# A change to a kernel

A Trainium2 kernel in raw Bass. Each change is traced through the code before it is run; then its result is given, and at the end why.

## The inputs

From the reference program:

~~~python
D_MODEL = 1024
BATCH = 1
SEQ = 2048
DEPTH = 1
N_MIXERS = 2
N_DIFF_LAYERS = (DEPTH + N_MIXERS - 1) // N_MIXERS
N_RET_LAYERS = DEPTH // N_MIXERS
DIFF_HEADS = 8
DIFF_HEAD_DIM = D_MODEL // DIFF_HEADS // 2
DIFF_V_DIM = 2 * DIFF_HEAD_DIM
Q_BLOCK = 128
NUM_BUCKETS = 32
MAX_EXACT = NUM_BUCKETS // 2
MAX_DISTANCE = 128
RET_HEADS = 4
RET_QK_DIM = D_MODEL
RET_HEAD_DK = RET_QK_DIM // RET_HEADS
RET_V_DIM = 2 * D_MODEL
RET_HEAD_DV = RET_V_DIM // RET_HEADS
RET_CHUNK = 128
RET_IN_DIM = 2 * RET_QK_DIM + 2 * RET_V_DIM
N_GROUPS = 4
EXPERTS_PER_GROUP = 8
N_EXPERTS = N_GROUPS * EXPERTS_PER_GROUP
TOP_K_INNER = 2
EXPERT_FF = D_MODEL // 2
ROW_BLOCK = 128
RMS_EPS = 1e-6
SUBLN_EPS = 1e-5
kernel_name = "hybrid_diffattn_retnet_hmoe"
_drawn_inputs = setup_inputs
def setup_inputs(seed: int = 0) -> dict:
    key = jax.random.key(seed)
    ks = jax.random.split(key, 20)
    def nrm(k, shape, scale):
        return jax.random.normal(k, shape, jnp.float32) * scale
    return {
        "x": nrm(ks[0], (BATCH, SEQ, D_MODEL), 1.0),
        "rel_bias_table": nrm(ks[1], (NUM_BUCKETS, DIFF_HEADS), 0.2),
        "norm_mix": 1.0 + nrm(ks[2], (DEPTH, D_MODEL), 0.01),
        "norm_ffn": 1.0 + nrm(ks[3], (DEPTH, D_MODEL), 0.01),
        "norm_final": 1.0 + nrm(ks[4], (D_MODEL,), 0.01),
        "diff_w_in": nrm(ks[5], (N_DIFF_LAYERS, D_MODEL, 3 * D_MODEL), D_MODEL ** -0.5),
        "diff_lambda_qk": nrm(ks[6], (N_DIFF_LAYERS, 4, DIFF_HEAD_DIM), 0.1),
        "diff_subln": 1.0 + nrm(ks[7], (N_DIFF_LAYERS, DIFF_V_DIM), 0.01),
        "diff_w_out": nrm(ks[8], (N_DIFF_LAYERS, D_MODEL, D_MODEL), D_MODEL ** -0.5),
        "ret_w_in": nrm(ks[9], (N_RET_LAYERS, D_MODEL, RET_IN_DIM), D_MODEL ** -0.5),
        "ret_w_out": nrm(ks[10], (N_RET_LAYERS, RET_V_DIM, D_MODEL), RET_V_DIM ** -0.5),
        "moe_w_group": nrm(ks[11], (DEPTH, D_MODEL, N_GROUPS), D_MODEL ** -0.5),
        "moe_b_group": nrm(ks[12], (DEPTH, N_GROUPS), 0.01),
        "moe_w_expert": nrm(ks[13], (DEPTH, D_MODEL, N_EXPERTS), D_MODEL ** -0.5),
        "moe_b_expert": nrm(ks[14], (DEPTH, N_EXPERTS), 0.01),
        "moe_w_gate": nrm(ks[15], (DEPTH, N_EXPERTS, D_MODEL, EXPERT_FF), D_MODEL ** -0.5),
        "moe_w_up": nrm(ks[16], (DEPTH, N_EXPERTS, D_MODEL, EXPERT_FF), D_MODEL ** -0.5),
        "moe_w_down": nrm(ks[17], (DEPTH, N_EXPERTS, EXPERT_FF, D_MODEL), EXPERT_FF ** -0.5),
    }
def setup_inputs(seed=0):
    import zlib
    import numpy as np
    out = dict(_drawn_inputs(seed))
    spreads = {}
    factors = {'norm_mix': 3.012,
     'norm_ffn': 3.744,
     'norm_final': 5.755,
     'diff_subln': 3.761,
     'moe_b_group': 7.57,
     'moe_b_expert': 4.816}
    for name, (base, spread) in spreads.items():
        noise = np.random.default_rng([zlib.crc32(name.encode()), seed]).standard_normal(out[name].shape)
        drawn = base * np.exp(spread * noise) if base else spread * noise
        out[name] = jnp.asarray(drawn.astype(out[name].dtype))
    for name, factor in factors.items():
        out[name] = (out[name] * factor).astype(out[name].dtype)
    return out
~~~

## The kernel

This version passes the check below. Parts that the changes do not touch are left out, as marked.

~~~python
from contextlib import ExitStack
import concourse.bass as bass
from concourse import mybir
F32 = mybir.dt.float32
F32R = mybir.dt.float32r
I32 = mybir.dt.int32
U32 = mybir.dt.uint32
ALU = mybir.AluOpType
ACT = mybir.ActivationFunctionType
AX = mybir.AxisListType
P = 128
SEQ = 2048
D = 1024
TILES = SEQ // P
KC = D // P
HEADS = 8
# ... lines 17 to 21 left out
def gate(eng, sem, value, passed):
    eng.wait_ge(sem, value)
    eng.sem_inc(passed, 1)
# ... lines 25 to 27 left out
        for lanes in (slice(0, HALF), slice(HALF, P)):
# ... lines 29 to 31 left out
def project(nc, io, keep, scratch, sem):
# ... lines 33 to 39 left out
    with ExitStack() as ctx:
        def sb(name, shape, dt=F32):
            return ctx.enter_context(nc.sbuf_tensor(name, shape, dt))
# ... lines 43 to 48 left out
        xt, k0 = keep["xt"], keep["k0"]
# ... lines 50 to 68 left out
        passed = sem("passed")
# ... lines 70 to 233 left out
        def _(pe):
# ... lines 235 to 253 left out
            pe.wait_ge(squared, TILES + SQUARED0)
# ... lines 255 to 257 left out
            pe.wait_ge(hn_lo, TILES + 2)
            with pe.Fori(0, QKB // 2) as b2:
                for half in range(2):
                    pe.wait_ge(w_split, b2 * 2 + (half + 2))
                    for n in range(8):
                        if half == 0 and n == 2:
                            pe.wait_ge(z_set, 7)
                        pe.wait_ge(out_lo, b2 * 16 + (half * 8 + n + 1))
# ... lines 266 to 272 left out
            with pe.Fori(0, VB // 2) as b2:
                for half in range(2):
                    pe.wait_ge(w_split, b2 * 2 + (QKB + half + 2))
                    for n in range(TILES):
                        pe.wait_ge(out_lo, b2 * (2 * TILES) + (QK_FILLS + half * TILES + n + 1))
                        k = 0
                        for w, h in TERMS:
                            for c in range(KC):
                                mm = pe.matmul(ps[:, n % 8, 0:WB], h[:, c, n * P:(n + 1) * P], w[:, half, c, :],
# ... lines 282 to 287 stand in the diff
    WIDE = 1024
    QUADS = (FIRST_QUAD, 0, 3, 1)
# ... lines 290 to 292 left out
    quads = [(h, j) for h in range(HEADS) for j in QUADS]
# ... lines 294 to 302 left out
    NG, NR, NC, NU = len(quads), len(rows), len(pieces), len(units)
    first_piece = [min(c for c in range(NC) if pieces[c][0] == r) for r in range(NR)]
    last_piece = [max(c for c in range(NC) if pieces[c][0] == r) for r in range(NR)]
# ... lines 306 to 319 left out
    slot_of = {c: n for n, cs in slots.items() for c in cs}
    def ring(capacity):
        at, live, offsets, frees, freed = 0, [], [], [], -1
# ... lines 323 to 355 left out
    with ExitStack() as ctx:
        def sb(name, shape, dt=F32):
            return ctx.enter_context(nc.sbuf_tensor(name, shape, dt))
        k_st = (keep["k0"], sb("k_st", [P, 2, SEQ], F32R))
        v_st = sb("v_st", [P, 2, TILES, P])
        p0_ring = sb("p0_ring", [P, P0])
        p1_ring = keep["p1_ring"]
# ... lines 363 to 383 left out
        ident = keep["ident"]
        s = lambda name: sem("b_" + name)
        k_in, v_in, q_in = ([s(f"{n}{k}") for k in range(2)] for n in ("k_in", "v_in", "q_in"))
        scored, taken, peaked, raised = s("scored"), s("taken"), s("peaked"), s("raised")
        inverted, coefed, scaled, mixed = s("inverted"), s("coefed"), s("scaled"), s("mixed")
        turned, t_out, summed = s("turned"), s("t_out"), s("summed")
# ... lines 390 to 396 stand in the diff
            return p0_ring[:, p0_at[r] + k0:p0_at[r] + k1]
        def p1(r, k0, k1):
            return p1_ring[:, p1_at[r] + k0:p1_at[r] + k1]
        def load_k(eng, h):
            for hl in range(2):
                eng.dma_start(k_st[h % 2][hl * HALF:(hl + 1) * HALF].bitcast(F32),
                              scratch["qk"][HEADS + h, hl].rearrange("(m d) t -> d m t", m=2)).then_inc(k_in[h % 2], 16)
        def load_near(eng, h):
            eng.dma_start(near[:, h % 2, :], scratch["near"][h]).then_inc(k_in[h % 2], 16)
        def load_v(eng, h):
            eng.dma_start(v_st[:, h % 2], scratch["v"][h].rearrange("t p e -> p t e")).then_inc(v_in[h % 2], 16)
# ... lines 408 to 411 left out
        def _(sp):
# ... lines 413 to 419 left out
            sp.wait_ge(nil_set, 1)
            for dump in (scratch["h2"], scratch["x2"]):
                sp.dma_start(dump[SEQ:SEQ + P].rearrange("p (k d) -> p k d", k=4),
                             nil[:, :].unsqueeze(1).to_broadcast([P, 4, D // 4])).then_inc(nil_out, 16)
            for n in range(BEGIN, END):
# ... lines 425 to 428 left out
                for h in range(2, HEADS):
# ... lines 430 to 433 left out
                    if last_unit[4 * (h - 2) + 3] + V_LAG + 1 == n:
                        gate(sp, summed, last_unit[4 * (h - 2) + 3] + 1, passed)
                        load_v(sp, h)
                for g in range(NG):
                    if last_unit[g] + V_LAG + 4 == n:
                        h, j = quads[g]
# ... lines 440 to 449 stand in the diff
        @block.gpsimd
        def _(pool):
            pool.memset(nil[:, :], 0.0).then_inc(nil_set, 1)
            for r, (g, i) in enumerate(rows):
                w = (i + 1) * P
                pool.wait_ge(coefed, r + 1)
                pool.tensor_scalar(p1(r, 0, w), p1(r, 0, w), coef[:, r % 8, :], 0.0, ALU.mult, ALU.add).then_inc(scaled, 1)
                pool.wait_ge(scaled, r + 1)
                pool.tensor_tensor(p0(r, 0, w), p0(r, 0, w), p1(r, 0, w), ALU.add).then_inc(mixed, 1)
        @block.scalar
        def _(act):
            act.wait_ge(dotted, 2)
            nc.scalar.activation(edots[:, :], dots[:, :], ACT.Exp).then_inc(lam_set, 1)
            for n in range(BEGIN, END):
                if 0 <= n < NU:
# ... lines 465 to 468 left out
                    nc.scalar.activation(aT[:, n % A_RING, a0 * P:], ps_t[:, turn_of["T", n] % 2, a0 * P:],
                                         ACT.Copy).then_inc(t_out, 1)
                for g in range(NG):
                    if last_unit[g] + V_LAG == n:
# ... lines 473 to 475 left out
                        nc.scalar.activation(oT[:, :], ps_o[:, g % 2, :], ACT.Copy).then_inc(oT_set, 1)
# ... lines 477 to 482 left out
        def _(dve):
            dve.wait_ge(lq_in, 16)
            for k in range(2):
                nc.vector.tensor_tensor_reduce(lq[:, 2 * k, :], lq[:, 2 * k, :], lq[:, 2 * k + 1, :], 1.0, 0.0,
                                               ALU.mult, ALU.add, dots[:, k:k + 1]).then_inc(dotted, 1)
# ... lines 488 to 492 left out
            def take(c):
                r, m, k0, n = pieces[c]
# ... lines 495 to 554 left out
        def _(pe):
            def score(c):
                r, m, k0, n = pieces[c]
# ... lines 558 to 609 left out
            for n in range(BEGIN, END):
# ... lines 611 to 614 left out
                if 0 <= n - V_LAG < NU:
                    add_v(n - V_LAG)
# ... lines 617 to 628 stand in the diff
GS, DS = 4, 2
GC, DC = KC // GS, FC // DS
# ... lines 631 to 633 left out
def load_gate_up(sp, io, raw, gu_in, e, j):
    sp.dma_start(raw[:, j, :, 0, :], expert_rows(io["moe_w_gate"], e, j, GC)).then_inc(gu_in[j], 16)
    sp.dma_start(raw[:, j, :, 1, :], expert_rows(io["moe_w_up"], e, j, GC)).then_inc(gu_in[j], 16)
def mix_and_route(nc, io, keep, scratch, sem):
# ... lines 638 to 658 stand in the diff
        ss2, rt2, ri2 = sb("ss2", [P, 1]), sb("rt2", [P, 1]), sb("ri2", [P, 1])
        lg = sb("lg", [P, 8])
        le = sb("le", [P, EXPERTS])
        gm, gi = sb("gm", [P, 8]), sb("gi", [P, 8], U32)
        gf, g8 = sb("gf", [P, 1]), sb("g8", [P, 1])
        gmask = sb("gmask", [P, GROUPS_E])
# ... lines 665 to 671 left out
        before = sb("before", [P, EXPERTS])
# ... lines 673 to 675 left out
        tok_f, tokw = sb("tok_f", [P, 1]), sb("tokw", [P, 2, 2, 2], I32)
        x5, e5 = sb("x5", [P, 2, 5]), sb("e5", [P, 2, 5])
        e_sum, den = sb("e_sum", [P, 1]), sb("den", [P, 1])
        iota_e, iota_ef = sb("iota_e", [P, EXPERTS], I32), sb("iota_ef", [P, EXPERTS])
        iota_p, iota_pf = sb("iota_p", [P, 1], I32), sb("iota_pf", [P, 1])
        ones, tri = sb("ones", [P, P]), sb("tri", [P, P])
        lanes, empty = sb("lanes", [P, SLOTS // P], I32), sb("empty", [P, SLOTS // P, 2], I32)
# ... lines 683 to 685 left out
        cmp = sb("cmp", [P, EXPERTS])
        tabf, tabi = sb("tabf", [P, COLS]), sb("tabi", [P, COLS], I32)
        ps_a = ctx.enter_context(nc.psum_tensor("ps_a", [P, D], F32))
        ps_b = ctx.enter_context(nc.psum_tensor("ps_b", [P, D], F32))
        ps_c = ctx.enter_context(nc.psum_tensor("ps_c", [P, D], F32))
        ps_d = ctx.enter_context(nc.psum_tensor("ps_d", [P, 512], F32))
# ... lines 692 to 698 stand in the diff
        const_in, made, gain_in, gain_set, index_set = (
            s("const_in"), s("made"), s("gain_in"), s("gain_set"), s("index_set"))
        squared, summed, rooted, inverted, normed = (s(n) for n in ("squared", "summed", "rooted", "inverted", "normed"))
        turned, oT_hi_set, oT_lo_set, projected, x2_set = (s(n) for n in ("turned", "oT_hi", "oT_lo", "projected", "x2"))
# ... lines 703 to 708 left out
        empty_set, weighed, exped = s("empty"), s("weighed"), s("exped")
        gu_in = [sem(f"d_gu_in{j}") for j in range(GS)]
        d_in = [sem(f"d_d_in{j}") for j in range(DS)]
        passed = sem("passed")
# ... lines 713 to 716 left out
        def steps(eng, step, after_first=None, before_loop=None):
            for n in range(DEEP):
                step(n, n % 2, n)
                if n == 0 and after_first:
                    after_first()
            if before_loop:
                before_loop()
            pairs = (TILES - 1 - DEEP) // 2
            with eng.Fori(0, pairs) as it:
                for j in range(2):
                    step(it * 2 + (DEEP + j), (DEEP + j) % 2, DEEP)
            for n in range(DEEP + 2 * pairs, TILES + DEEP):
                step(n, n % 2, n)
        def has(at, lag):
            return 0 <= at - lag < TILES
        def uses(t, q):
            return t * 8 - 8 * q if q else t * 8
# ... lines 734 to 750 stand in the diff
                    t = n - 2
                    gate(sp, h2_set, t + 1, passed)
                    sp.dma_start(tile_of(scratch["x2"], t), x2[:, par, :]).then_inc(x2_out[par], 16)
                    sp.dma_start(tile_of(scratch["h2"], t), h2[:, par, :]).then_inc(h2_out[par], 16)
                if has(at, 0):
                    gate(sp, x2_out[par], uses(n, par) + OUT0, passed)
                    sp.dma_start(x2[:, par, :], x_rows[bass.ds(n, 1)].rearrange("o p d -> (o p) d")).then_inc(x_in[par], 16)
            steps(sp, step, before_loop=lambda: [load_gate_up(sp, io, keep["gu_raw"][:, 0], gu_in, 0, j) for j in range(GS)])
            gate(sp, projected, TILES + PROJECTED0, passed)
            for j in range(DS):
                sp.dma_start(keep["d_raw"][:, j, :, :], expert_rows(io["moe_w_down"], 0, j, DC)).then_inc(d_in[j], 16)
            for j in range(GS):
                load_gate_up(sp, io, keep["gu_raw"][:, 1], gu_in, 1, j)
            sp.wait_ge(tab_set, 1)
# ... lines 765 to 777 stand in the diff
            pool.wait_ge(made, 10)
            pool.affine_select(out=tri[:, :], in_=ones[:, :], compare_op=ALU.is_gt, fill=0.0, base=0,
                               pattern=[[1, P]], channel_multiplier=-1).then_inc(made, 1)
            pool.wait_ge(empty_set, 1)
            pool.dma_start(scratch["slots"].rearrange("(p n) o -> p (n o)", p=P),
                           empty[:, :, :].rearrange("p n o -> p (n o)")).then_inc(scattered[1], SCATTERED0)
            pool.wait_ge(scattered[1], SCATTERED0)
            def step(n, par, at):
# ... lines 786 to 793 left out
            steps(pool, step)
            pool.wait_ge(scattered[1], TILES * 16 + SCATTERED0)
            for k in range(2):
                pool.wait_ge(x2_out[k], 8 * TILES + OUT0)
                pool.wait_ge(h2_out[k], 8 * TILES + OUT0)
# ... lines 799 to 805 stand in the diff
                    act.wait_ge(x2_set, t + (1 + X2_0))
                    act.wait_ge(rooted2, t + ROOTED2_0)
                    nc.scalar.activation(sq2[:, :], x2[:, par, :], ACT.Square, accum_out=ss2[:, :]).then_inc(squared2, 1)
                    act.wait_ge(squared2, t + 1)
                    nc.scalar.activation(rt2[:, :], ss2[:, :], ACT.Sqrt, bias=eps6[:, 0:1], scale=1.0 / D).then_inc(rooted2, 1)
                if has(at, 0):
                    act.wait_ge(o_in[par], uses(n, par) + 16)
                    act.wait_ge(summed, n + SUMMED0)
# ... lines 814 to 819 stand in the diff
                    nc.scalar.activation(e5[:, q, :], x5[:, q, :], ACT.Exp).then_inc(exped, 1)
                if has(at, 0):
                    act.wait_ge(turned, n + (1 + TURNED0))
                    act.wait_ge(projected, n + (PROJECTED0 - 1))
                    nc.scalar.activation(oT_hi[:, par, :], ps_a[:, :], ACT.Copy, scale=sub_gs[:, 0:1]).then_inc(oT_hi_set, 1)
                if has(at, 2):
                    t = n - 2
# ... lines 827 to 839 stand in the diff
            dve.sem_inc(x2_set, X2_0)
            dve.sem_inc(both_set, BOTH0)
            dve.sem_inc(slot_set, SLOT0)
            dve.sem_inc(freed, FREED0)
            for k in range(2):
                dve.sem_inc(x2_out[k], OUT0)
# ... lines 846 to 859 stand in the diff
                    k[0] += 1
                    ins.then_inc(done, 1)
                    if alone:
                        gate(dve, done, first + k[0], passed)
# ... lines 864 to 866 left out
            def step(n, par, at):
                if has(at, 2):
# ... lines 869 to 871 left out
                    nc.vector.tensor_tensor(x2[:, par, :], ps_b[:, :], x2[:, par, :], ALU.add).then_inc(x2_set, 1)
# ... lines 873 to 876 left out
                    nc.vector.scalar_tensor_tensor(out=h2[:, par, :], in0=x2[:, par, :], scalar=ri2[:, 0:1],
                                                   in1=g2_row[:, :], op0=ALU.mult, op1=ALU.mult).then_inc(h2_set, 1)
                if has(at, 0):
                    dve.wait_ge(squared, n + 1)
                    nc.vector.tensor_reduce(ssh[:, :], sq[:, :].rearrange("p (h e) -> p h e", h=HEADS), AX.X,
                                            ALU.add).then_inc(summed, 1)
                    dve.wait_ge(rooted, n + 1)
                    nc.vector.reciprocal(rih[:, :], rth[:, :]).then_inc(inverted, 1)
                    dve.wait_ge(inverted, n + 1)
# ... lines 886 to 891 stand in the diff
                    place(n - 5, 1 - par)
                if has(at, 0):
                    dve.wait_ge(oT_hi_set, n + 1)
                    nc.vector.scalar_tensor_tensor(out=oT_lo[:, par, :], in0=ps_a[:, :], scalar=sub_gs[:, 0:1],
                                                   in1=oT_hi[:, par, :].bitcast(F32), op0=ALU.mult,
                                                   op1=ALU.subtract).then_inc(oT_lo_set, 1)
            def choose(t, q):
# ... lines 899 to 919 left out
                nc.vector.tensor_tensor(both[:, q, :], own[:, q, 0, :], own[:, q, 1, :], ALU.add).then_inc(both_set, 1)
            def place(t, q):
# ... lines 922 to 932 left out
                link(nc.vector.scalar_tensor_tensor(out=den[:, :], in0=e5[:, q, 4:5], scalar=1.0, in1=e_sum[:, :],
                                                    op0=ALU.add, op1=ALU.mult))
                dve.wait_ge(freed, t + FREED0)
                weight = tokw[:, q, :, 1].bitcast(F32)
                link(nc.vector.reciprocal(weight[:, 0:1], den[:, :]))
                link(nc.vector.tensor_tensor(weight[:, 1:2], weight[:, 0:1], e5[:, q, 4:5], ALU.mult))
# ... lines 939 to 951 stand in the diff
            link(nc.vector.tensor_scalar(nb_i[:, :], cnt_i[:, :], P.bit_length() - 1, None, ALU.logical_shift_right))
            link(nc.vector.tensor_scalar(nb[:, :], nb_i[:, :], 1.0, None, ALU.max))
            link(nc.vector.tensor_tensor_scan(upto[:, :], one_e[:, :], nb[:, :], 0.0, ALU.mult, ALU.add))
            link(nc.vector.tensor_tensor(start[:, :], upto[:, :], nb[:, :], ALU.subtract))
            nc.vector.tensor_copy(tabf[:, 4:5], upto[:, EXPERTS - 1:EXPERTS])
            nc.vector.tensor_scalar(tabf[:, 7:8], upto[:, EXPERTS - 1:EXPERTS], -2.0, None, ALU.add)
# ... lines 958 to 968 left out
            link(nc.vector.scalar_tensor_tensor(out=tabf[:, 1:2], in0=tabf[:, 0:1], scalar=float(SEQ), in1=tabf[:, 6:7],
                                                op0=ALU.mult, op1=ALU.add))
            link(nc.vector.tensor_copy(tabi[:, :], tabf[:, :]))
            nc.vector.tensor_scalar(tabi[:, 5:6], tabi[:, 0:1], 1, 1, ALU.bitwise_and, ALU.bitwise_xor).then_inc(tab_set, 1)
        def route_tensor(pe):
            pe.sem_inc(turned, TURNED0)
# ... lines 975 to 981 stand in the diff
                    pe.wait_ge(h2_set, t + 1)
                    pe.wait_ge(h2T_set, t + H2T0)
                    for c in range(KC):
                        mm = pe.transpose(ps_c[:, c * P:(c + 1) * P], h2[:, par, c * P:(c + 1) * P], ident[:, :])
                    mm.then_inc(turned2, 1)
            def route(n, at):
# ... lines 988 to 993 stand in the diff
                        mm = pe.matmul(ps_d[:, 0:ROUTES], h2T[:, c * P:(c + 1) * P], w_r[:, c, :], start=c == 0,
                                       stop=c == KC - 1)
                    mm.then_inc(routed, 1)
            def step(n, par, at):
                if has(at, 1):
                    t, q = n - 1, 1 - par
                    pe.wait_ge(oT_lo_set, t + (1 + OT_LO0))
                    pe.wait_ge(x2_set, t + X2_0)
# ... lines 1002 to 1007 stand in the diff
                            k += 1
                    mm.then_inc(projected, 1)
                if has(at, 0):
# ... lines 1011 to 1015 left out
                if at < TILES:
                    turn_h2(n, par, at)
                    route(n, at)
                else:
                    route(n, at)
# ... lines 1021 to 1034 stand in the diff
def run_experts(nc, io, keep, scratch, sem, routing):
    with ExitStack() as ctx:
        def sb(name, shape, dt=F32):
            return ctx.enter_context(nc.sbuf_tensor(name, shape, dt, align_bytes=64))
        ctx.enter_context(nc.sbuf_tensor("gu_place", [P, 2, GS, GC, 2, FF], F32))
# ... lines 1040 to 1042 left out
        ctx.enter_context(nc.sbuf_tensor("d_place", [P, DS, DC, D], F32))
# ... lines 1044 to 1060 left out
        s = lambda name: sem("d_" + name)
# ... lines 1062 to 1068 left out
        passed = sem("passed")
# ... lines 1070 to 1073 left out
        COL_EXPERT, COL_LIST, COL_NEXT, COL_FIRST, COL_BLOCKS, COL_HALF, COL_MOST = 0, 1, 2, 3, 4, 5, 7
# ... lines 1075 to 1142 left out
        def _(act):
            route_scalar(act)
            def gu_high(e, half, freed, slots):
                for j in slots:
# ... lines 1147 to 1149 left out
                    nc.scalar.activation(gu_hi[:, j * GC:(j + 1) * GC], raw(half, j), ACT.Copy).then_inc(gu_hi_set, 1)
            def d_high(e, freed):
                for j in range(DS):
# ... lines 1153 to 1155 left out
                    nc.scalar.activation(d_hi[:, j * DC:(j + 1) * DC, :], d_raw[:, j], ACT.Copy).then_inc(d_hi_set, 1)
            def x_high(b):
                act.wait_ge(x_turned, b + (1 + X_TURNED0))
                nc.scalar.activation(xT_hi[:, :], ps_x[:, :], ACT.Copy).then_inc(x_hi_set, 1)
            def take_y(k):
                act.wait_ge(d_used, k * DS + D_USED0)
                act.wait_ge(held, k * 2 + 7)
                nc.scalar.activation(y_sb[:, :], ps_y[:, :], ACT.Copy, scale=lists[:, 0, 1:2].bitcast(F32)).then_inc(y_taken, 1)
            def iteration(b, first):
                e = look(act, b, COL_EXPERT, 0, EXPERTS - 1)
                more = look(act, b, COL_NEXT, 0, 1)
                half = look(act, b, COL_HALF, 0, 1)
# ... lines 1168 to 1178 left out
                        d_high(e, b * DS + (D_USED0 - DS))
                act.wait_ge(h_turned, b + 1)
# ... lines 1181 to 1186 stand in the diff
            with act.Fori(1, n) as b:
                iteration(b, False)
            take_y(n)
        @block.vector
        def _(dve):
# ... lines 1192 to 1196 left out
            def gu_low(e, half, slots):
                for j in slots:
                    dve.wait_ge(gu_hi_set, e * GS + (j + 1))
                    nc.vector.tensor_tensor(gu_lo[:, j * GC:(j + 1) * GC], raw(half, j),
                                            gu_hi[:, j * GC:(j + 1) * GC].bitcast(F32), ALU.subtract).then_inc(gu_split, 1)
                    dve.wait_ge(gu_split, e * GS + (j + 1 + GU_SPLIT0))
                    dve.sem_inc(gu_ready, 1)
            def d_low(e):
                for j in range(DS):
                    dve.wait_ge(d_hi_set, e * DS + (j + 1))
                    nc.vector.tensor_tensor(d_lo[:, j * DC:(j + 1) * DC, :], d_raw[:, j],
                                            d_hi[:, j * DC:(j + 1) * DC, :].bitcast(F32), ALU.subtract).then_inc(d_split, 1)
                    dve.wait_ge(d_split, e * DS + (j + 1 + D_SPLIT0))
                    dve.sem_inc(d_ready, 1)
            def x_low(b):
                dve.wait_ge(x_hi_set, b + 1)
                nc.vector.tensor_tensor(xT_lo[:, :], ps_x[:, :], xT_hi[:, :].bitcast(F32), ALU.subtract).then_inc(x_lo_set, 1)
            def iteration(b, first):
                e = look(dve, b, COL_EXPERT, 0, EXPERTS - 1)
                more = look(dve, b, COL_NEXT, 0, 1)
                half = look(dve, b, COL_HALF, 0, 1)
# ... lines 1218 to 1229 left out
                if not first:
                    with dve.If(new > 0):
                        d_low(e)
                    with dve.Else():
# ... lines 1234 to 1239 stand in the diff
            n = blocks_of(dve)
            iteration(0, True)
# ... lines 1242 to 1244 left out
        def _(pe):
# ... lines 1246 to 1254 left out
            def gate_up(b, ahead=None):
                pe.wait_ge(x_lo_set, b + 1)
                for c in range(KC):
# ... lines 1258 to 1261 left out
                    cs = slice(c * P, (c + 1) * P)
# ... lines 1263 to 1297 left out
def finish(nc, io, keep, scratch, sem, out):
    with ExitStack() as ctx:
        def sb(name, shape, dt=F32):
            return ctx.enter_context(nc.sbuf_tensor(name, shape, dt))
        acc = sb("acc", [P, TILES, D])
        sq = sb("sq5", [P, D])
# ... lines 1304 to 1311 left out
        passed = sem("passed")
# ... lines 1313 to 1347 left out
def build(nc, io, out):
    with ExitStack() as ctx:
        sems = {}
        def sem(name):
            if name not in sems:
                sems[name] = ctx.enter_context(nc.semaphore(name))
            return sems[name]
        def sb(name, shape, dt=F32):
            return ctx.enter_context(nc.sbuf_tensor(name, shape, dt))
        keep = {"ident": sb("ident", [P, P]), "ident_set": sem("ident_set")}
        scratch = {
            "qk": nc.dram_tensor("qk", (2 * HEADS, 2, P, SEQ), F32).ap(),
            "v": nc.dram_tensor("v", (HEADS, TILES, P, P), F32).ap(),
            "z": nc.dram_tensor("z_rows", (HEADS, 3 * P), F32).ap(),
            "near": nc.dram_tensor("near_rows", (HEADS, P, 2 * P), F32).ap(),
            "o": nc.dram_tensor("o_rows", (SEQ, D), F32).ap(),
            "x2": nc.dram_tensor("x2_rows", (SEQ + P, D), F32).ap(),
            "h2": nc.dram_tensor("h2_rows", (SEQ + P, D), F32).ap(),
            "slots": nc.dram_tensor("slots", (SLOTS, 2), I32).ap(),
            "tab": nc.dram_tensor("tab", (P, COLS), I32).ap(),
        }
        ctx.enter_context(nc.sbuf_tensor("edge", [P, 24], F32, side="right"))
        p1 = ctx.enter_context(ExitStack())
        with nc.sbuf_tensor("w_raw", [P, KC, D // 4], F32, side="right") as w_raw:
            with nc.sbuf_tensor("stage", [P, 4, D], F32R, side="right") as stage:
                keep["w_raw"], keep["stage"] = w_raw, stage
# ... lines 1374 to 1379 stand in the diff
            with nc.sbuf_tensor("q_first", [P, 2, 2, 512], F32R) as q_first:
                keep["q_first"] = q_first
                with nc.sbuf_tensor("w_place", [P, 2, D], F32):
# ... lines 1383 to 1397 stand in the diff
_INS = ["x", "rel_bias_table", "norm_mix", "norm_ffn", "norm_final", "diff_w_in", "diff_lambda_qk", "diff_subln",
        "diff_w_out", "moe_w_group", "moe_b_group", "moe_w_expert", "moe_b_expert", "moe_w_gate", "moe_w_up",
# ... lines 1400 to 1409 left out
def kernel(**inputs):
# ... lines 1411 to 1414 left out
    arrays, io = {}, {}
    for name in _INS:
        a = np.ascontiguousarray(inputs[name])
        arrays["in_" + name] = a
        io[name] = nc.dram_tensor("in_" + name, a.shape, mybir.dt.from_np(a.dtype), kind="ExternalInput").ap()
    a = distance_buckets()
    arrays["in_bucket_of_distance"] = a
    io["bucket_of_distance"] = nc.dram_tensor("in_bucket_of_distance", a.shape, F32, kind="ExternalInput").ap()
# ... lines 1423 to 1425 left out
~~~

## The check

Each version is built for the chip and then run in the instruction-level simulator with its race detector on. The run must end, and the outputs must be finite and agree with the reference within bounds. A version can fail by a data race, a semaphore race, a deadlock, NaN or inf, wrong values, a read of memory that it has not written, or a refusal by the build. The simulator fills memory that was never written with NaN and refuses most reads of bytes that still belong to an earlier tile.

## Change 1, to the kernel above

~~~diff
--- before.py
+++ after.py
@@ -282,6 +282,9 @@
                                                start=k == 0, stop=k == 23)
                                 k += 1
                         mm.then_inc(filled, 1)
+EXPERTS = 32
+GROUPS_E = 4
+ROUTES = GROUPS_E + EXPERTS
 def attend(nc, io, keep, scratch, sem):
     SCALE = HALF ** -0.5
     NEAR = 2 * P
@@ -390,7 +393,10 @@
         oT_set, o_set = s("oT_set"), s("o_set")
         o_out = [s("o_out0"), s("o_out1")]
         lq_in, dotted, lam_set = s("lq_in"), s("dotted"), s("lam_set")
-        nil_set, nil_out, wo_in = s("nil_set"), s("nil_out"), s("wo_in")
+        nil_set, nil_out = s("nil_set"), s("nil_out")
+        wo_in = (s("wo_in0"), s("wo_in1"))
+        gain_in, const_in, o_in = sem("c_gain_in"), sem("c_const_in"), [sem("c_o_in0"), sem("c_o_in1")]
+        CONSTANTS_AT = 40
         passed = sem("passed")
         block = ctx.enter_context(nc.Block())
         def p0(r, k0, k1):
@@ -440,10 +446,26 @@
                         gate(sp, o_set, g + 1, passed)
                         sp.dma_start(scratch["o"][j * 512:(j + 1) * 512, h * P:(h + 1) * P].rearrange("(a p) e -> p a e", a=4),
                                      o_sb[:, g % 2]).then_inc(o_out[g % 2], 16)
+                if n == CONSTANTS_AT:
+                    sp.dma_start(keep["sub_g"][:, :], io["diff_subln"].rearrange("o p -> p o")).then_inc(gain_in, 16)
+                    g2_row, w_r, b_r = keep["g2_row"], keep["w_r"], keep["b_r"]
+                    sp.dma_start(g2_row[:, :], io["norm_ffn"].to_broadcast([P, D])).then_inc(const_in, 16)
+                    sp.dma_start(w_r[:, :, 0:GROUPS_E], io["moe_w_group"].rearrange("o (c p) n -> p (o c) n", p=P)).then_inc(const_in, 16)
+                    sp.dma_start(w_r[:, :, GROUPS_E:], io["moe_w_expert"].rearrange("o (c p) n -> p (o c) n", p=P)).then_inc(const_in, 16)
+                    sp.dma_start(b_r[:, 0:GROUPS_E], io["moe_b_group"].to_broadcast([P, GROUPS_E])).then_inc(const_in, 16)
+                    sp.dma_start(b_r[:, GROUPS_E:], io["moe_b_expert"].to_broadcast([P, EXPERTS])).then_inc(const_in, 16)
+                if slot_of[last_piece[16 * (HEADS - 2) + 15]] + 1 == n:
+                    gate(sp, scored, last_piece[16 * (HEADS - 2) + 15] + 1, passed)
+                    for half in range(2):
+                        cs = slice(half * (KC // 2), (half + 1) * (KC // 2))
+                        sp.dma_start(keep["wo_raw"][:, cs], io["diff_w_out"].rearrange("o (c p) n -> p (o c) n", p=P)[:, cs]
+                                     ).then_inc(wo_in[half], 16)
                 if n == NU:
                     gate(sp, mixed, NR, passed)
-                    sp.dma_start(keep["wo_raw"], io["diff_w_out"].rearrange("o (c p) n -> p (o c) n", p=P)
-                                 [:, 0:KC // 2]).then_inc(wo_in, 16)
+                    g = quads.index((HEADS - 1, 0))
+                    gate(sp, o_out[g % 2], 16 * (g // 2 + 1), passed)
+                    for t in range(2):
+                        sp.dma_start(keep["o_t"][:, t, :], scratch["o"][t * P:(t + 1) * P, :]).then_inc(o_in[t], 16)
             sp.wait_ge(nil_out, 32)
             for k in range(2):
                 sp.wait_ge(o_out[k], 16 * NG // 2)
@@ -617,12 +639,9 @@
                 for g in range(NG):
                     if last_unit[g] + V_LAG + 2 == n:
                         turn_back(g)
-EXPERTS = 32
-GROUPS_E = 4
 PER_GROUP = EXPERTS // GROUPS_E
 FF = 512
 FC = FF // P
-ROUTES = GROUPS_E + EXPERTS
 SLOTS = EXPERTS * SEQ + P
 BLOCKS_MAX = 2 * SEQ // P + EXPERTS
 COLS = 8
@@ -638,21 +657,18 @@
     with ExitStack() as ctx:
         def sb(name, shape, dt=F32):
             return ctx.enter_context(nc.sbuf_tensor(name, shape, dt))
-        wo_raw = (keep["wo_raw"], sb("wo_raw_rest", [P, KC // 2, D]))
+        wo_raw, o_t = keep["wo_raw"], keep["o_t"]
+        g2_row, w_r, b_r, sub_g = keep["g2_row"], keep["w_r"], keep["b_r"], keep["sub_g"]
         wo_hi = sb("wo_hi", [P, KC, D], F32R)
         wo_lo = sb("wo_lo", [P, KC, D], F32R)
-        o_t = sb("o_t", [P, 2, D])
-        sq = sb("sq", [P, D])
-        sq2 = sb("sq2", [P, D])
-        oT_hi = sb("oT_hi", [P, 2, D], F32R)
-        oT_lo = sb("oT_lo", [P, 2, D], F32R)
         x2 = sb("x2", [P, 2, D])
         h2 = sb("h2", [P, 2, D])
         h2T = sb("h2T", [P, D])
-        g2_row = sb("g2_row", [P, D])
-        w_r = sb("w_r", [P, KC, ROUTES])
-        b_r = sb("b_r", [P, ROUTES])
-        sub_g = sb("sub_g", [P, 1])
+        sq = sb("sq", [P, D])
+        sq2 = sb("sq2", [P, D])
+        sb("spare", [P, D])
+        oT_hi = sb("oT_hi", [P, 2, D], F32R)
+        oT_lo = sb("oT_lo", [P, 2, D], F32R)
         sub_gs = sb("sub_gs", [P, 1])
         eps5, eps6 = sb("eps5", [P, 1]), sb("eps6", [P, 1])
         ssh, rth, rih = sb("ssh", [P, HEADS]), sb("rth", [P, HEADS]), sb("rih", [P, HEADS])
@@ -692,7 +708,7 @@
         ps_e = ctx.enter_context(nc.psum_tensor("ps_e", [P, 512], F32))
         ident, start = keep["ident"], sb("start", [P, EXPERTS])
         s = lambda name: sem("c_" + name)
-        wo_in = (sem("b_wo_in"), s("wo_in"))
+        wo_in = (sem("b_wo_in0"), sem("b_wo_in1"))
         wo_hi_set, wo_split = s("wo_hi_set"), s("wo_split")
         o_in = [s("o_in0"), s("o_in1")]
         x_in = [s("x_in0"), s("x_in1")]
@@ -734,17 +750,8 @@
         def tile_of(dram, t):
             return dram.rearrange("(t p) d -> t p d", p=P)[bass.ds(t, 1)].rearrange("o p d -> (o p) d")
         def route_sync(sp):
-            sp.dma_start(o_t[:, 0, :], tile_of(scratch["o"], 0)).then_inc(o_in[0], 16)
-            sp.dma_start(sub_g[:, :], io["diff_subln"].rearrange("o p -> p o")).then_inc(gain_in, 16)
-            sp.dma_start(wo_raw[1][:, :, :], io["diff_w_out"].rearrange("o (c p) n -> p (o c) n", p=P)[:, KC // 2:]
-                         ).then_inc(wo_in[1], 16)
-            sp.dma_start(g2_row[:, :], io["norm_ffn"].to_broadcast([P, D])).then_inc(const_in, 16)
-            sp.dma_start(w_r[:, :, 0:GROUPS_E], io["moe_w_group"].rearrange("o (c p) n -> p (o c) n", p=P)).then_inc(const_in, 16)
-            sp.dma_start(w_r[:, :, GROUPS_E:], io["moe_w_expert"].rearrange("o (c p) n -> p (o c) n", p=P)).then_inc(const_in, 16)
-            sp.dma_start(b_r[:, 0:GROUPS_E], io["moe_b_group"].to_broadcast([P, GROUPS_E])).then_inc(const_in, 16)
-            sp.dma_start(b_r[:, GROUPS_E:], io["moe_b_expert"].to_broadcast([P, EXPERTS])).then_inc(const_in, 16)
             def step(n, par, at):
-                if has(at, -1):
+                if has(at, -1) and at > 0:
                     gate(sp, turned, n + TURNED0, passed)
                     sp.dma_start(o_t[:, 1 - par, :], tile_of(scratch["o"], n + 1)).then_inc(o_in[1 - par], 16)
                 if has(at, 2):
@@ -765,13 +772,13 @@
             sp.dma_start(scratch["tab"], tabi[:, :]).then_inc(tab_set, 16)
             sp.wait_ge(tab_set, 17)
         def route_gpsimd(pool):
+            pool.memset(eps5[:, :], 1e-5).then_inc(made, 1)
+            pool.memset(eps6[:, :], 1e-6).then_inc(made, 1)
             pool.memset(empty[:, :, :], 0).then_inc(made, 1)
             pool.memset(ones[:, :], 1.0).then_inc(made, 1)
             pool.memset(one_e[:, :], 1.0).then_inc(made, 1)
             pool.memset(before[:, :], 0.0).then_inc(made, 1)
             pool.memset(lg[:, :], LOWEST).then_inc(made, 1)
-            pool.memset(eps5[:, :], 1e-5).then_inc(made, 1)
-            pool.memset(eps6[:, :], 1e-6).then_inc(made, 1)
             pool.iota(iota_e[:, :], pattern=[[1, EXPERTS]], base=0, channel_multiplier=0).then_inc(made, 1)
             pool.iota(iota_p[:, :], pattern=[[0, 1]], base=0, channel_multiplier=1).then_inc(made, 1)
             pool.iota(lanes[:, :], pattern=[[1, SLOTS // P]], base=0, channel_multiplier=SLOTS // P).then_inc(made, 1)
@@ -799,7 +806,11 @@
         def route_scalar(act):
             act.sem_inc(rooted2, ROOTED2_0)
             act.wait_ge(gain_set, 1)
-            act.wait_ge(made, 10)
+            act.wait_ge(made, 2)
+            def split_high(chunks):
+                for c in chunks:
+                    act.wait_ge(wo_in[2 * c // KC], 16)
+                    nc.scalar.activation(wo_hi[:, c, :], wo_raw[:, c, :], ACT.Copy).then_inc(wo_hi_set, 1)
             def step(n, par, at):
                 if has(at, 2):
                     t = n - 2
@@ -814,6 +825,8 @@
                     nc.scalar.activation(sq[:, :], o_t[:, par, :], ACT.Square).then_inc(squared, 1)
                     act.wait_ge(summed, n + (1 + SUMMED0))
                     nc.scalar.activation(rth[:, :], ssh[:, :], ACT.Sqrt, bias=eps5[:, 0:1], scale=1.0 / P).then_inc(rooted, 1)
+                if at == 0:
+                    split_high(range(KC // 2))
                 if has(at, 5):
                     q = 1 - par
                     act.wait_ge(chosen, (n - 5) * 13 + 13)
@@ -827,13 +840,7 @@
                     act.wait_ge(turned2, t + 1)
                     act.wait_ge(routed, t + ROUTED0)
                     nc.scalar.activation(h2T[:, :], ps_c[:, :], ACT.Copy).then_inc(h2T_set, 1)
-            def split_high():
-                for half in range(2):
-                    act.wait_ge(wo_in[half], 16)
-                    for c in range(KC // 2):
-                        nc.scalar.activation(wo_hi[:, half * (KC // 2) + c, :], wo_raw[half][:, c, :],
-                                             ACT.Copy).then_inc(wo_hi_set, 1)
-            steps(act, step, after_first=split_high)
+            steps(act, step, after_first=lambda: split_high(range(KC // 2, KC)))
         def route_vector(dve):
             dve.sem_inc(summed, SUMMED0)
             dve.sem_inc(oT_lo_set, OT_LO0)
@@ -846,14 +853,11 @@
                 dve.sem_inc(h2_out[k], OUT0)
             dve.wait_ge(gain_in, 16)
             nc.vector.tensor_scalar(sub_gs[:, :], sub_g[:, :], 1.0 - LAMBDA_INIT, None, ALU.mult).then_inc(gain_set, 1)
-            dve.wait_ge(made, 10)
-            nc.vector.tensor_scalar(empty[:, :, 0], lanes[:, :], P - 1, SEQ, ALU.bitwise_and, ALU.bitwise_or
-                                    ).then_inc(empty_set, 1)
-            nc.vector.tensor_copy(iota_ef[:, :], iota_e[:, :]).then_inc(index_set, 1)
-            nc.vector.tensor_copy(iota_pf[:, :], iota_p[:, :]).then_inc(index_set, 1)
-            dve.wait_ge(index_set, 2)
-            nc.vector.tensor_scalar(tok_f[:, 0:1], iota_pf[:, :], -float(P), None, ALU.add).then_inc(index_set, 1)
-            dve.wait_ge(index_set, 3)
+            def split_low(chunks):
+                for c in chunks:
+                    dve.wait_ge(wo_hi_set, c + 1)
+                    nc.vector.tensor_tensor(wo_lo[:, c, :], wo_raw[:, c, :], wo_hi[:, c, :].bitcast(F32),
+                                            ALU.subtract).then_inc(wo_split, 1)
             def chain(done, first):
                 k = [0]
                 def link(ins, alone=False):
@@ -886,6 +890,8 @@
                     ot = o_t[:, par, :].rearrange("p (h e) -> p h e", h=HEADS)
                     nc.vector.tensor_tensor(ot, ot, rih[:, :].unsqueeze(2).to_broadcast([P, HEADS, P]),
                                             ALU.mult).then_inc(normed, 1)
+                if at == 0:
+                    split_low(range(KC // 2))
                 if has(at, 4):
                     choose(n - 4, par)
                 if has(at, 5):
@@ -939,13 +945,18 @@
                 nc.vector.tensor_copy(tokw[:, q, :, 0], tok_f[:, 0:1].to_broadcast([P, 2]))
                 link(nc.vector.tensor_tensor(before[:, :], before[:, :], both[:, q, :], ALU.add))
                 nc.vector.tensor_copy(slot[:, q, :], slot_f[:, :]).then_inc(slot_set, 1)
-            def split_low():
-                for c in range(KC):
-                    dve.wait_ge(wo_hi_set, c + 1)
-                    nc.vector.tensor_tensor(wo_lo[:, c, :], wo_raw[2 * c // KC][:, c % (KC // 2), :], wo_hi[:, c, :].bitcast(F32),
-                                            ALU.subtract).then_inc(wo_split, 1)
+            def rest_and_indices():
+                split_low(range(KC // 2, KC))
+                dve.wait_ge(made, 10)
+                nc.vector.tensor_scalar(empty[:, :, 0], lanes[:, :], P - 1, SEQ, ALU.bitwise_and, ALU.bitwise_or
+                                        ).then_inc(empty_set, 1)
+                nc.vector.tensor_copy(iota_ef[:, :], iota_e[:, :]).then_inc(index_set, 1)
+                nc.vector.tensor_copy(iota_pf[:, :], iota_p[:, :]).then_inc(index_set, 1)
+                dve.wait_ge(index_set, 2)
+                nc.vector.tensor_scalar(tok_f[:, 0:1], iota_pf[:, :], -float(P), None, ALU.add).then_inc(index_set, 1)
+                dve.wait_ge(index_set, 3)
                 dve.wait_ge(const_in, 16 * 5)
-            steps(dve, step, after_first=split_low)
+            steps(dve, step, after_first=rest_and_indices)
             link = chain(tabled, 0)
             dve.wait_ge(counted, 1)
             link(nc.vector.tensor_scalar(cnt_i[:, :], ps_e[:, 0:EXPERTS], float(P - 1), None, ALU.add))
@@ -975,7 +986,6 @@
             pe.sem_inc(projected, PROJECTED0)
             pe.sem_inc(routed, ROUTED0)
             pe.sem_inc(h2T_set, H2T0)
-            pe.wait_ge(made, 11)
             def turn_h2(n, par, at):
                 if has(at, 2):
                     t = n - 2
@@ -988,6 +998,8 @@
                 if has(at, 3):
                     t = n - 3
                     pe.wait_ge(h2T_set, t + (1 + H2T0))
+                    if at == 3:
+                        pe.wait_ge(const_in, 16 * 5)
                     if at > 3:
                         pe.wait_ge(chosen, t * 13 + -12)
                     for c in range(KC):
@@ -1002,6 +1014,8 @@
                     k = 0
                     for o, w in ((oT_lo, wo_hi), (oT_hi, wo_lo), (oT_hi, wo_hi)):
                         for c in range(KC):
+                            if at == 1 and k < 2 * KC:
+                                pe.wait_ge((wo_hi_set, wo_split)[k // KC], c + 1)
                             for j in range(2):
                                 mm = pe.matmul(ps_b[:, j * 512:(j + 1) * 512], o[:, q, c * P:(c + 1) * P],
                                                w[:, c, j * 512:(j + 1) * 512], start=k == 0, stop=k == 23)
@@ -1021,14 +1035,13 @@
                     turn_h2(n, par, at)
                 if has(at, 4):
                     t, q = n - 4, par
+                    if at == 4:
+                        pe.wait_ge(made, 11)
                     pe.wait_ge(both_set, t + (1 + BOTH0))
                     pe.wait_ge(slot_set, t + SLOT0)
                     pe.matmul(ps_e[:, 0:EXPERTS], ones[:, :], before[:, :], start=True, stop=False)
                     pe.matmul(ps_e[:, 0:EXPERTS], tri[:, :], both[:, q, :], start=False, stop=True).then_inc(ranked, 1)
-            def weights_in():
-                pe.wait_ge(wo_split, KC)
-                pe.wait_ge(const_in, 16 * 5)
-            steps(pe, step, after_first=weights_in)
+            steps(pe, step)
             pe.wait_ge(slot_set, TILES + SLOT0)
             pe.matmul(ps_e[:, 0:EXPERTS], ones[:, :], before[:, :], start=True, stop=True).then_inc(counted, 1)
     return route_sync, route_gpsimd, route_scalar, route_vector, route_tensor
@@ -1181,6 +1194,7 @@
                 nc.scalar.activation(hT_hi[:, :], ps_h[:, :], ACT.Copy).then_inc(h_hi_set, 1)
             gu_high(0, 0, None, range(GS))
             x_high(0)
+            act.wait_ge(sem("c_tab_set"), 17)
             d_high(0, None)
             n = blocks_of(act)
             iteration(0, True)
@@ -1234,6 +1248,9 @@
                         dve.sem_inc(d_ready, DS)
                 dve.wait_ge(h_hi_set, b + 1)
                 nc.vector.tensor_tensor(hT_lo[:, :], ps_h[:, :], hT_hi[:, :].bitcast(F32), ALU.subtract).then_inc(h_lo_set, 1)
+            for k in range(2):
+                dve.wait_ge(sem(f"c_x2_out{k}"), 8 * TILES + 1)
+                dve.wait_ge(sem(f"c_h2_out{k}"), 8 * TILES + 1)
             gu_low(0, 0, range(GS))
             x_low(0)
             d_low(0)
@@ -1374,6 +1391,9 @@
         keep["p1_ring"] = p1.enter_context(nc.sbuf_tensor("p1_ring", [P, 24 * 256], F32, side="right"))
         with nc.sbuf_tensor("xt", [P, 4, D], F32, side="right") as xt:
             keep["xt"] = xt
+        with nc.sbuf_tensor("wo_raw", [P, KC, D], F32, side="right") as wo_raw:
+            keep["wo_raw"] = wo_raw
+        keep["o_t"] = keep["p1_ring"][:, 0:2 * D].rearrange("p (a d) -> p a d", a=2)
         k0 = ctx.enter_context(ExitStack())
         keep["k0"] = k0.enter_context(nc.sbuf_tensor("k0", [P, 2, SEQ], F32R, side="right"))
         with nc.sbuf_tensor("hn_place", [P, 2, KC, SEQ], F32):
@@ -1383,15 +1403,16 @@
                     with nc.sbuf_tensor("near_both", [P, 2, 2 * P], F32) as near_both:
                         keep["near_both"] = near_both
         project(nc, io, keep, scratch, sem)
-        keep["wo_raw"] = keep["p1_ring"][:, 0:KC // 2 * D].rearrange("p (c n) -> p c n", c=KC // 2)
+        for name, shape in (("g2_row", [P, D]), ("w_r", [P, KC, ROUTES]), ("b_r", [P, ROUTES]), ("sub_g", [P, 1])):
+            keep[name] = k0.enter_context(nc.sbuf_tensor(name, shape, F32, side="right"))
         attend(nc, io, keep, scratch, sem)
-        k0.close()
         with nc.sbuf_tensor("gu_raw", [P, 2, GS, GC, 2, FF], F32) as gu_raw:
             with nc.sbuf_tensor("gu_split_place", [P, 2, KC, 2, FF], F32):
                 with nc.sbuf_tensor("d_raw", [P, DS, DC, D], F32) as d_raw:
                     keep["gu_raw"], keep["d_raw"] = gu_raw, d_raw
         with nc.sbuf_tensor("gu_first", [P, GS, GC, 2, FF], F32):
             routing = mix_and_route(nc, io, keep, scratch, sem)
+        k0.close()
         p1.close()
         run_experts(nc, io, keep, scratch, sem, routing)
         finish(nc, io, keep, scratch, sem, out)
~~~

### Trace

1. Hunks in order.
- `EXPERTS`, `GROUPS_E`, `ROUTES` move above `attend`.
- `wo_in` becomes two semaphores; `gain_in`, `const_in` and `o_in` are named early; `CONSTANTS_AT = 40`.
- SP in `attend` loads `sub_g`, `g2_row`, `w_r`, `b_r` at slot 40. It loads `wo_raw` in two halves after head 6 is scored, and `o_t` tiles 0 and 1 at `NU`.
- `mix_and_route` takes these from `keep`, reorders left tiles and adds `spare`.
- `route_sync` drops its early loads and skips the tile load at `at == 0`.
- Pool does `eps5`, `eps6` first. ScalarE waits `made` 2 and splits `wo` in two parts, as does VectorE. The index setup moves after the second low split.
- PE drops `made` 11 and `weights_in`, adding waits at `at` 1, 3 and 4.
- Experts: ACT waits `c_tab_set` 17, DVE waits the four output semaphores.
- `build`: `wo_raw` [P, 8, 1024] on the right side, opened and closed; `o_t` over `p1_ring`; four constants pushed on the `k0` stack; `k0.close()` moves after mixing.

2. Names. `ROUTES` is now defined before `build` and `attend` run. `s` in `mix_and_route` prefixes `c_`, and `attend` uses `sem("c_gain_in")`, `sem("c_const_in")`, `sem("c_o_in0")`; `b_wo_in0/1` match `s("wo_in0")`. All names agree.

3. `o_t`. It is `p1_ring[:, 0:2048]` of 6144 columns. Is the ring dead? The load follows `gate(sp, mixed, NR, passed)`, and `mixed` rises after the last read of each `p1`. That closes the ring. Is DRAM row block 0 to 255 stored? `QUADS` puts 0 at index 1, so `g` for (7, 0) is 29, parity 1. The wait is 16 * 15 = 240. Quads 1, 3, ..., 29 are 15 stores, and every head's `j == 0` quad is odd. Quad 31 shares this semaphore, but its store comes at `last_unit[31] + V_LAG + 4`, after `NU`, so it cannot fill the count.

4. SP trips in mixing. At `n = 0` the tile 1 load is skipped, having been issued already. At `n = 1` tile 2 goes to slot 0 after `gate(sp, turned, n + TURNED0, passed)`. Tile 0 waits `o_in[0]` 16, tile 1 waits `o_in[1]` at `uses(1, 1) + 16` = 16, and tile 2 waits 32. Counts agree.

5. Weight splitting. ACT at trip 0 waits `wo_in[2 * c // KC]`: c 0 to 3 gives 0, c 4 to 7 gives 1. `wo_hi_set` counts 1 to 8 over both parts, and DVE waits `c + 1`. PE at `at == 1` waits `wo_hi_set` for k 0 to 7 and `wo_split` for k 8 to 15; the third term reuses `wo_hi`, already waited. ACT trip 0's first high half (c 0 to 3) needs only its own `rooted` work and `wo_in` first, and DVE's `normed` precedes `split_low`. No cycle appears.

6. Dropped waits. ACT uses `eps5` and `eps6`, the first two `made` increments. Both come from Pool memsets, whose order of completion is held by the count: 2 means two instructions complete, and Pool's instructions follow a FIFO. PE waits `const_in` 80 before `w_r`, and `made` 11 before `ones` and `tri`. `before` is covered too. DVE reads `g2_row` and `b_r` from later trips, after the 80 wait in `rest_and_indices`.

7. Left layout, offset by `ident`. `gu_first` is 32 KiB, `wo_hi` 32 to 64, `wo_lo` 64 to 96, `x2` 96 to 104, `h2` 104 to 112, `h2T` to 116, `sq`, `sq2`, `spare` to 128, `oT_hi` to 136, `oT_lo` to 144. `gu_raw` is 64 KiB, the split place 64, so `d_raw` is 128 to 144. The `d_raw` load waits `projected` for all tiles, when both oT tiles are dead. `gu_raw[:, 1]` covers `wo_hi`, also dead. `OUT0` is in left-out lines, so the DVE constant `8 * TILES + 1` cannot be compared in full.

8. Right layout. Let X be the lower edge of `p1_ring`. `xt` opens and closes, then `wo_raw` opens and closes, so its 8 * 1024 * 4 = 32768 bytes are [X - 32768, X). `k0` is opened next from the same edge: 2 * 2048 * 4 = 16384 bytes, [X - 16384, X). `wo_raw` chunks 4 to 7 lie on `k0`; chunks 0 to 3 lie below it, unreserved by anyone.

9. What is then put below `k0`? After `project`, `k0.enter_context(nc.sbuf_tensor(name, shape, F32, side="right"))` pushes `g2_row`, 4096 bytes, at [X - 20480, X - 16384). Chunk 3 of `wo_raw` is X - 32768 + 3 * 4096 = X - 20480, up to X - 16384. These are the same bytes. `w_r` (8 * 36 * 4 = 1152), `b_r` (144) and `sub_g` (4) come next, inside chunk 2. Would a different push order save it? No: `wo_raw` is closed before `k0` is pushed, and nothing reserves its lower half.

10. Are those writes ordered? At slot 40 SP issues `sp.dma_start(g2_row[:, :], ...).then_inc(const_in, 16)` and the `w_r`, `b_r`, `sub_g` loads. Later it passes `gate(sp, scored, last_piece[16 * (HEADS - 2) + 15] + 1, passed)` and issues `wo_raw[:, 0:4]`, which writes chunks 2 and 3. The gate follows PE scoring, which reads no constant. No printed line waits on `const_in` or `gain_in` before that load; their waits are in `mix_and_route`. The Trainium skill's DMA page says two DMAs on one queue or engine are not ordered in their writes, and that only a wait on the first one's completion semaphore orders them. So two writes of the same bytes have no wait on the first one's own semaphore between them.

11. Values. With the first set landed long before, chunks 2 and 3 of the weights stand where the gain row and router weights should be. DVE would multiply by `g2_row` holding output weights, and PE would route with wrong `w_r`: finite, wrong results. If the constants landed later, `wo` would be wrong instead. Either way the result is bad.

12. Remaining places. Whether attention's own left tiles reach [X - 32768, X - 16384) depends on left-out sizes. The matmul operands and dtypes are unchanged; the DMAs are plain fp32 on SP, which is legal. The experts' waits add no cycle that is visible.

13. Weighing. The overlap of `wo_raw` with `g2_row`, `w_r`, `b_r` and `sub_g` is fixed by the allocation order. The write pair occurs in `attend`, before any wrong value reaches an output. The race detector should therefore report the first `wo_raw` half against the constant loads. Wrong values are the second possibility, should that pair be taken as ordered.

Verdict before the run: it fails with a data race (chance of passing: 5 in 100).

### Result

The version read memory that it had not written, or went out of bounds.

~~~text
RuntimeError: Attempt to read data for sbuf tensor sub_g (id: 35) accessed memory that's potentially conflicting with
  - wo_raw (line 1394, 
~~~

## Trying a fix

Step 9 found this overlap. The message's `sub_g` (id 35) lies in chunk 2 of `wo_raw`, whose allocation is line 1394; the message is cut there. Chunks 0 to 3 need reserved bytes: `k0` holds four chunks, the unused 4096 columns of `p1_ring` the others.

~~~diff
--- before.py
+++ after.py
@@ -457,8 +457,6 @@
                 if slot_of[last_piece[16 * (HEADS - 2) + 15]] + 1 == n:
                     gate(sp, scored, last_piece[16 * (HEADS - 2) + 15] + 1, passed)
-                    for half in range(2):
-                        cs = slice(half * (KC // 2), (half + 1) * (KC // 2))
-                        sp.dma_start(keep["wo_raw"][:, cs], io["diff_w_out"].rearrange("o (c p) n -> p (o c) n", p=P)[:, cs]
-                                     ).then_inc(wo_in[half], 16)
+                    sp.dma_start(keep["wo_raw"][0][:, :, :], io["diff_w_out"].rearrange("o (c p) n -> p (o c) n", p=P)
+                                 [:, 0:KC // 2]).then_inc(wo_in[0], 16)
                 if n == NU:
                     gate(sp, mixed, NR, passed)
@@ -467,4 +465,6 @@
                     for t in range(2):
                         sp.dma_start(keep["o_t"][:, t, :], scratch["o"][t * P:(t + 1) * P, :]).then_inc(o_in[t], 16)
+                    sp.dma_start(keep["wo_raw"][1][:, :, :], io["diff_w_out"].rearrange("o (c p) n -> p (o c) n", p=P)
+                                 [:, KC // 2:]).then_inc(wo_in[1], 16)
             sp.wait_ge(nil_out, 32)
             for k in range(2):
@@ -811,5 +811,6 @@
                 for c in chunks:
                     act.wait_ge(wo_in[2 * c // KC], 16)
-                    nc.scalar.activation(wo_hi[:, c, :], wo_raw[:, c, :], ACT.Copy).then_inc(wo_hi_set, 1)
+                    nc.scalar.activation(wo_hi[:, c, :], wo_raw[2 * c // KC][:, c % (KC // 2), :],
+                                         ACT.Copy).then_inc(wo_hi_set, 1)
             def step(n, par, at):
                 if has(at, 2):
@@ -857,5 +858,5 @@
                 for c in chunks:
                     dve.wait_ge(wo_hi_set, c + 1)
-                    nc.vector.tensor_tensor(wo_lo[:, c, :], wo_raw[:, c, :], wo_hi[:, c, :].bitcast(F32),
+                    nc.vector.tensor_tensor(wo_lo[:, c, :], wo_raw[2 * c // KC][:, c % (KC // 2), :], wo_hi[:, c, :].bitcast(F32),
                                             ALU.subtract).then_inc(wo_split, 1)
             def chain(done, first):
@@ -1392,6 +1393,6 @@
         with nc.sbuf_tensor("xt", [P, 4, D], F32, side="right") as xt:
             keep["xt"] = xt
-        with nc.sbuf_tensor("wo_raw", [P, KC, D], F32, side="right") as wo_raw:
-            keep["wo_raw"] = wo_raw
+        with nc.sbuf_tensor("wo_raw", [P, KC // 2, D], F32, side="right") as wo_raw:
+            keep["wo_raw"] = (wo_raw, keep["p1_ring"][:, 2 * D:6 * D].rearrange("p (c n) -> p c n", c=KC // 2))
         keep["o_t"] = keep["p1_ring"][:, 0:2 * D].rearrange("p (a d) -> p a d", a=2)
         k0 = ctx.enter_context(ExitStack())
~~~

The first half now covers exactly the 16384 bytes of `k0`, dead after head 6 is scored; the second takes columns 2048 to 6143 of `p1_ring`, dead after `mixed` reaches `NR`. Neither touches the constants or `o_t`, and no new space is reserved. Each `wo_in` semaphore still receives 16. The main risk is a second conflict hidden by the first, in the experts' left-out tiles or at the block boundary. Chance of passing: 77 in 100.

The patched version passed the check.

The run confirms that the overlap was the fault: with four chunks on `k0` and four in `p1_ring`, the check passes. The patched version was not run on a chip. It is a cure, and it gives up part of the change: chunks 4 to 7 of the weights are loaded at `NU`, not after head 6. Before the change it was chunks 0 to 3 that were loaded at `NU`, and chunks 4 to 7 came in `route_sync`. The forecast's doubt about the experts' tiles rested on left-out lines, and no conflict there showed.

## Why change 1 failed

The rule comes from the stated check: most reads of bytes that belong to another tensor are refused. Before the change the constants and `wo_raw_rest` were left tiles of `mix_and_route`, open together, and the first half lay in `p1_ring`, which stayed open. No two of them could share bytes.

By the code's arithmetic a chip would be harmed too (not run): the weights and the constants share bytes, so on those bytes they cannot both survive.

The trace in hindsight. Steps 8 and 9 found the real overlap, and step 11 followed the overwritten constants to their reads. Step 13 then chose the wrong outcome: "The race detector should therefore report the first `wo_raw` half against the constant loads." It assumed that this write pair would be reported, and ranked only wrong values behind it. The check above states that the simulator "refuses most reads of bytes that still belong to an earlier tile". The first read of an overwritten constant meets such a refusal before any value can be compared.

The skill's DMA page wants a wait on the first transfer's semaphore, and none is printed before the `wo_raw` load. The message shows no report of that pair and does not say why.

Step 3 counted 240 correctly, but it did not ask whether quad 29's store is issued before SP blocks on `o_out` at `NU`. The patched version keeps that gate and passes.

To carry over. When a buffer is allocated and closed to share a later tensor's place, compare its bytes with everything pushed afterwards, not only with the intended tensor. Where two names share bytes, check the first read of the overwritten name for a refusal before forecasting a race or wrong values.
